# A change to a kernel

A Trainium2 kernel in Tile. Each change is traced through the code before it is run; then its result is given, and at the end why.

## The inputs

From the reference program:

~~~python
D_MODEL = 1024
BATCH = 1
SEQ = 2048
DEPTH = 1
ATT_HEADS = 8
ATT_KV_HEADS = 2
ATT_HEAD_DIM = 128
ATT_GROUP = ATT_HEADS // ATT_KV_HEADS
ROPE_THETA = 500000.0
ROPE_FRACTION = 4
IDX_HEADS = 4
IDX_DIM = 64
TOPK_MAX = 256
Q_BLOCK = 128
SSM_EXPAND = 2
SSM_D_INNER = SSM_EXPAND * D_MODEL
SSM_HEAD_DIM = 64
SSM_HEADS = SSM_D_INNER // SSM_HEAD_DIM
SSM_GROUPS = 4
SSM_STATE = 128
SSM_CONV = 4
SSM_CHUNK = 128
N_BRANCHES = 2
EPS = 1e-6
ATT_Q_DIM = ATT_HEADS * ATT_HEAD_DIM
ATT_KV_DIM = ATT_KV_HEADS * ATT_HEAD_DIM
ATT_ROT_DIM = ATT_HEAD_DIM // ROPE_FRACTION
IDX_ROT_DIM = IDX_DIM // ROPE_FRACTION
SSM_CONV_DIM = SSM_D_INNER + 2 * SSM_GROUPS * SSM_STATE
IN_SPLITS = (ATT_Q_DIM, ATT_KV_DIM, ATT_KV_DIM, ATT_Q_DIM, IDX_HEADS * IDX_DIM, IDX_DIM, IDX_HEADS,
             SSM_D_INNER, SSM_CONV_DIM, SSM_HEADS, N_BRANCHES * D_MODEL)
IN_DIM = sum(IN_SPLITS)
kernel_name = "hybrid_dsa_mamba2_gated_block"
_drawn_inputs = setup_inputs
def setup_inputs(seed: int = 0) -> dict:
    key = jax.random.key(seed)
    ks = jax.random.split(key, 24)
    nrm = jax.random.normal
    f32 = jnp.float32
    dt0 = jnp.exp(jax.random.uniform(ks[14], (DEPTH, SSM_HEADS), dtype=f32)
                  * (np.log(0.1) - np.log(0.001)) + np.log(0.001))
    return {
        "x": nrm(ks[0], (BATCH, SEQ, D_MODEL), f32),
        "c": nrm(ks[1], (BATCH, D_MODEL), f32),
        "positions": jnp.broadcast_to(jnp.arange(SEQ, dtype=jnp.int32)[None, :], (BATCH, SEQ)),
        "ada_w": nrm(ks[2], (DEPTH, D_MODEL, 3 * D_MODEL), f32) * (0.5 * D_MODEL ** -0.5),
        "ada_b": nrm(ks[3], (DEPTH, 3 * D_MODEL), f32) * 0.01,
        "norm_g": 1.0 + 0.1 * nrm(ks[4], (DEPTH, D_MODEL), f32),
        "w_in": nrm(ks[5], (DEPTH, D_MODEL, IN_DIM), f32) * D_MODEL ** -0.5,
        "q_norm_g": 1.0 + 0.1 * nrm(ks[6], (DEPTH, ATT_HEAD_DIM), f32),
        "k_norm_g": 1.0 + 0.1 * nrm(ks[7], (DEPTH, ATT_HEAD_DIM), f32),
        "idx_k_ln_g": 1.0 + 0.1 * nrm(ks[8], (DEPTH, IDX_DIM), f32),
        "idx_k_ln_b": 0.01 * nrm(ks[9], (DEPTH, IDX_DIM), f32),
        "conv_w": nrm(ks[10], (DEPTH, SSM_CONV, SSM_CONV_DIM), f32) * SSM_CONV ** -0.5,
        "conv_b": 0.01 * nrm(ks[11], (DEPTH, SSM_CONV_DIM), f32),
        "dt_bias": dt0 + jnp.log(-jnp.expm1(-dt0)),
        "a_log": jnp.log(jax.random.uniform(ks[12], (DEPTH, SSM_HEADS), f32, 1.0, 16.0)),
        "d_skip": 1.0 + 0.1 * nrm(ks[13], (DEPTH, SSM_HEADS), f32),
        "ssm_norm_g": 1.0 + 0.1 * nrm(ks[15], (DEPTH, SSM_D_INNER), f32),
        "w_branch_att": nrm(ks[16], (DEPTH, ATT_Q_DIM, D_MODEL), f32) * ATT_Q_DIM ** -0.5,
        "w_branch_ssm": nrm(ks[17], (DEPTH, SSM_D_INNER, D_MODEL), f32) * SSM_D_INNER ** -0.5,
        "w_out": nrm(ks[18], (DEPTH, D_MODEL, D_MODEL), f32) * D_MODEL ** -0.5,
    }
def setup_inputs(seed=0):
    import zlib
    import numpy as np
    out = dict(_drawn_inputs(seed))
    spreads = {}
    factors = {'ada_b': 8.0,
     'q_norm_g': 8.0,
     'k_norm_g': 8.0,
     'idx_k_ln_g': 8.0,
     'idx_k_ln_b': 42.59,
     'conv_b': 8.0,
     'd_skip': 5.792,
     'ssm_norm_g': 3.251}
    for name, (base, spread) in spreads.items():
        noise = np.random.default_rng([zlib.crc32(name.encode()), seed]).standard_normal(out[name].shape)
        drawn = base * np.exp(spread * noise) if base else spread * noise
        out[name] = jnp.asarray(drawn.astype(out[name].dtype))
    for name, factor in factors.items():
        out[name] = (out[name] * factor).astype(out[name].dtype)
    return out
~~~

## The kernel

This version passes the check below. Parts that the changes do not touch are left out, as marked.

~~~python
import math
from contextlib import ExitStack
import numpy as _np
import concourse.bass as bass
import concourse.tile as tile
from concourse import mybir
import concourse._compat as _compat
def _warn_once_fixed(msg, *args, **kwargs):
    pass
_compat.warn_once_per_call_stack = _warn_once_fixed
_compat.log.warn_once_per_call_stack = _warn_once_fixed
try:
# ... lines 13 to 22 left out
OP = mybir.AluOpType
# ... lines 24 to 26 left out
P = 128
# ... lines 28 to 33 left out
ID = 64
IDX_HALF = 8
SH = 32
SG = 4
SP = 64
EPS = 1e-6
THETA = 500000.0
BIG = 1e30
LOWEST = -3.0e38
C_Q, C_K, C_V, C_ZA = 0, 1024, 1280, 1536
C_QI, C_DT, C_G = 2560, 8004, 8036
C_ZS, C_X, C_B, C_C = 2884, 4932, 6980, 7492
def inv_freq(rot):
    return _np.power(_np.float32(THETA), -(_np.arange(0, rot, 2, dtype=_np.float32) / _np.float32(rot))).astype(_np.float32)
RATE_B = 0.4
# ... lines 49 to 63 stand in the diff
        self.S = a["x"].shape[1]
        self.HT = self.S // 2
        self.NT = self.S // P
        self.topk = min(256, self.S // 4)
        self.dram = ctx.enter_context(tc.tile_pool(name="scratch", bufs=1, space=DRAM))
        self.const = ctx.enter_context(tc.tile_pool(name="const", bufs=1))
# ... lines 70 to 76 stand in the diff
            try:
                r = next(self.bg[0])
                if r == 0:
                    break
                self.credit -= r
            except StopIteration:
                self.bg.pop(0)
        self.later = self.tc.cur_priority
        self.tc.cur_priority = main
    def drain(self, key=None):
        while self.bg and (key is None or key not in self.done):
            try:
                if next(self.bg[0]) == 0:
                    raise RuntimeError("background work waits for what never comes")
            except StopIteration:
                self.bg.pop(0)
    def banks(self, ctx, name, side="left", **bufs):
        pool = ctx.enter_context(self.tc.tile_pool(name=name, bufs=1, space=PSUM, side=side))
# ... lines 95 to 101 left out
        t.matmul(ps, sh, mh, start=start, stop=False)
        t.matmul(ps, sl, mh, start=False, stop=False)
        t.matmul(ps, sh, ml, start=False, stop=stop)
    def rsqrt(self, pool, v, n, eps=EPS, scale=1.0):
        nc = self.nc
        w = pool.tile([P, n], F32, name="rs_w", tag="rs_w", bufs=2)
        i = pool.tile([P, n], I32, name="rs_i", tag="rs_i", bufs=2)
        y = pool.tile([P, n], F32, name="rs_y", tag="rs_y", bufs=3)
        s = pool.tile([P, n], F32, name="rs_s", tag="rs_s", bufs=2)
        nc.vector.tensor_scalar(w, v, scale, eps, op0=OP.mult, op1=OP.add)
        nc.vector.tensor_scalar(i, w.bitcast(I32), 1, None, op0=OP.logical_shift_right)
        nc.vector.tensor_scalar(y.bitcast(I32), i, -1.0, 1597463007.0, op0=OP.mult, op1=OP.add)
        for _ in range(3):
            nc.vector.tensor_tensor(s, y, y, op=OP.mult)
            nc.vector.scalar_tensor_tensor(s, s, -0.5, w, op0=OP.mult, op1=OP.mult)
            nc.vector.scalar_tensor_tensor(y, s, 1.5, y, op0=OP.add, op1=OP.mult)
        return y
    def consts(self):
# ... lines 120 to 139 left out
        cp = tmp.enter_context(self.tc.tile_pool(name="cols", bufs=1))
# ... lines 141 to 163 left out
        nc.scalar.activation(self.sc, self.ca[:, 0:8], AF.Silu)
        def bcast(name, ap, n):
            t = c.tile([P, n], F32, name=name)
            nc.scalar.dma_start(t, ap.to_broadcast([P, n]))
# ... lines 168 to 175 left out
    def rope_tables(self):
        nc, c, NT = self.nc, self.const, self.NT
        nf = ROPE_HALF + IDX_HALF
        with self.tc.tile_pool(name="rope", bufs=1) as p:
            inv = p.tile([P, nf], F32, name="inv")
            for i, v in enumerate(list(inv_freq(2 * ROPE_HALF)) + list(inv_freq(2 * IDX_HALF))):
# ... lines 182 to 210 left out
    def mod_cols(self, pool, part):
        nc = self.nc
        acc = pool.tile([P, D], F32, name="adacc", tag="adacc", bufs=2)
        for k in range(KC):
            w = pool.tile([P, D], F32, name="adaw", tag="adaw", bufs=6)
            nc.sync.dma_start(w, self.a["ada_w"][0, k * P:(k + 1) * P, part * D:(part + 1) * D])
# ... lines 217 to 220 left out
        ps = self.bank("mm")
# ... lines 222 to 224 left out
    def modulation(self, pool):
# ... lines 226 to 228 left out
        for part in range(2):
            ps = self.mod_cols(pool, part)
            b = self.ca[:, 16 + 8 * part:24 + 8 * part]
            if part == 0:
# ... lines 233 to 238 left out
        ps = self.mod_cols(pool, 2)
# ... lines 240 to 246 left out
    def x_pair(self, row):
# ... lines 248 to 250 left out
        ss = p.tile([P, 2], F32, name="ss", bufs=2)
        for t in range(2):
            junk = p.tile([P, 512], F32, name="h", bufs=2)
            nc.scalar.activation(junk.bitcast(U8)[:, 0:D], x[:, t], AF.Square, accum_out=ss[:, t:t + 1])
        r = self.rsqrt(p, ss, 2, scale=1.0 / D)
# ... lines 256 to 258 left out
    def h_steps(self, h, x, half, tags):
# ... lines 260 to 262 left out
        for k in range(0, KC, 2):
# ... lines 264 to 269 left out
            for j in range(2):
                nc.scalar.activation(e[:, j], ps[:, j * 256:(j + 1) * 256], AF.Identity,
                                     bias=self.shift[:, k + j:k + j + 1], scale=self.amp[:, k + j:k + j + 1])
            nc.vector.tensor_copy(hi[:, k:k + 2, cs], e)
            nc.vector.tensor_tensor(lo[:, k:k + 2, cs], e, hi[:, k:k + 2, cs].bitcast(F32), op=OP.subtract)
            yield
    def h_new(self):
        sbs = self.HT // 512
        return tuple(self.hpool.tile([P, KC, 512], F32R, name=n, tag=n, bufs=sbs) for n in ("h_hi", "h_lo"))
    def h_gen(self, s, row, tags):
        x = [self.x_pair(row)]
        yield
        h = self.h_new()
        for half in range(2):
            if len(x) < 2 and half == 2 - self.xb:
                x.append(self.x_pair(row + 256))
            yield from self.h_steps(h, x[half], half, tags)
        self.h[s] = h
    def split_w(self, raw, cols=512):
# ... lines 289 to 292 left out
        self.w_eng.tensor_tensor(lo[:, :cols], raw[:, :cols], hi[:, :cols].bitcast(F32), op=OP.subtract)
        return hi, lo
    def w_tok(self, segs):
        cols = sum(n for _, n in segs)
        res = []
        for k in range(KC):
# ... lines 299 to 304 left out
            res.append((hi[:, :cols], lo[:, :cols]))
        return res
    def w_strip(self, c0):
        res = []
        w = self.a["w_in"][0].rearrange("(k p) c -> p k c", p=P)
        for j in range(2):
# ... lines 311 to 313 left out
            for k in range(4):
                res.append((hi[:, k * P:(k + 1) * P], lo[:, k * P:(k + 1) * P]))
# ... lines 316 to 318 left out
        ps = self.bank("mm")
# ... lines 320 to 325 left out
        ps = self.bank("mm")
# ... lines 327 to 330 left out
    def rope(self, pool, x1, x2, t0, nt, half, heads):
# ... lines 332 to 334 left out
        cos = self.cos[:, t0:t0 + nt, None, o:o + half].to_broadcast(sh)
        sin = self.sin[:, t0:t0 + nt, None, o:o + half].to_broadcast(sh)
# ... lines 337 to 342 left out
        nc.vector.tensor_tensor(x1, t[0], t[1], op=OP.subtract)
        nc.vector.tensor_tensor(x2, t[2], t[3], op=OP.add)
    def indexer_inputs(self, hf, w, g, beside):
        nc, p = self.nc, self.work
        nt = self.HT // P
        if hf not in self.dt:
            self.dt[hf] = self.const.tile([P, nt, SH], F32, name=f"dt{hf}")
        if True:
            t0 = hf * nt + 4 * g
            e = p.tile([P, 4, 324], F32, name="ie", bufs=1)
            for i in range(4):
# ... lines 354 to 356 left out
                for _ in range(2):
# ... lines 358 to 363 left out
            qd = self.dram.tile([4 * P, 256], F32, name=f"qi{hf}_{g}")
# ... lines 365 to 373 left out
            nc.vector.tensor_tensor(k, e[:, :, 256:320], mu[:, :, None].to_broadcast([P, 4, ID]), op=OP.subtract)
# ... lines 375 to 377 left out
            r = self.rsqrt(p, var, 4, scale=1.0 / ID)
            nc.vector.tensor_tensor(k, k, r[:, :, None].to_broadcast([P, 4, ID]), op=OP.mult)
            nc.vector.tensor_tensor(k, k, self.lng[:, None, :].to_broadcast([P, 4, ID]), op=OP.mult)
            nc.vector.tensor_tensor(k, k, self.lnb[:, None, :].to_broadcast([P, 4, ID]), op=OP.add)
# ... lines 382 to 391 left out
            nc.vector.tensor_tensor(self.kk[64:128, cs], ps[64:128], h[64:128].bitcast(F32), op=OP.subtract)
    def pieces(self, n):
        res, o = [], 0
        while n - o > 0:
# ... lines 396 to 398 left out
            res.append((o, m))
            o += m
        return res
    def index_scores(self, b, sc):
        nc, p = self.nc, self.spool
# ... lines 404 to 408 left out
        ps = self.bank("tr")
# ... lines 410 to 414 left out
        nc.vector.tensor_tensor(ql, ps, qh.bitcast(F32), op=OP.subtract)
        for o, m in self.pieces(n):
            for h in range(IH):
# ... lines 418 to 422 left out
                nc.scalar.activation(r[:, :m], s[:, :m], AF.Relu)
# ... lines 424 to 429 left out
            yield m * 4e-3 + 0.3
        nc.vector.tensor_tensor(sc[:, n - P:n], sc[:, n - P:n], self.keep, op=OP.min)
    def scores_of(self, blocks, tag):
        buf = self.spool.tile([P, 2048], F32, name="score" + tag, bufs=1)
        sc, o = [], 0
        for b in blocks:
            sc.append(buf[:, o:o + (b + 1) * P])
            o += (b + 1) * P
            yield from self.index_scores(b, sc[-1])
        return sc
    def small(self, n, dt, name):
        return self.spool.tile([P, n], dt, name=name, bufs=2)
    def count(self, sc, thr, op, cnt):
        for i, x in enumerate(sc):
            n = x.shape[1]
            junk = self.spool.tile([P, 2048], U8, name="junk", bufs=1)
            t = thr if isinstance(thr, float) else thr[:, i:i + 1]
            self.nc.vector.tensor_scalar(junk[:, :n], x, t, 0.0, op0=op, op1=OP.add, accum_out=cnt[:, i:i + 1])
    def search_exact(self, sc):
# ... lines 449 to 452 left out
        nc.vector.tensor_scalar(T, cnt, k - 0.5, 1.0, op0=OP.is_ge, op1=OP.subtract)
        yield
        for bit in range(30, -1, -1):
# ... lines 456 to 459 left out
            yield
        return T
    def search_sign(self, sc):
# ... lines 463 to 466 left out
        for i, x in enumerate(sc):
            nc.vector.memset(lim[:, i:i + 1], float(x.shape[1]) - 2 * k + 0.5)
        def signs(thr):
            for i, x in enumerate(sc):
                n = x.shape[1]
                junk = self.spool.tile([P, 2048], I8, name="sjunk", bufs=1)
                nc.scalar.activation(junk[:, :n], x, AF.Sign, scale=-1.0, bias=thr[:, i:i + 1],
# ... lines 474 to 477 left out
        nc.vector.tensor_scalar(T, acc, 1.0, None, op0=OP.subtract)
        yield
        for bit in range(30, -1, -1):
# ... lines 481 to 484 left out
            yield
# ... lines 486 to 494 left out
        nc.vector.tensor_tensor(hi, hi, c, op=OP.subtract)
# ... lines 496 to 507 left out
        yield
        return T
    def choose(self, blocks, sc, T):
        nc, p = self.nc, self.spool
# ... lines 512 to 516 left out
        yield 2.3
        for i, b in enumerate(blocks):
            prev = None
            t1 = tf[:, i:i + 1]
            for o in range(0, (b + 1) * P, 512):
# ... lines 522 to 525 left out
                self.done.add(f"mask{b}" if o + m == (b + 1) * P else None)
# ... lines 527 to 534 left out
                yield 3.2
    def select(self, bd, ba):
        sd = yield from self.scores_of(bd, "d")
        sa = yield from self.scores_of(ba, "a")
        runs = [self.search_exact(sd)]
        cost = sum(x.shape[1] for x in sd) * 1.05e-3 + 0.14 * len(sd) + 0.3
        if ba:
            runs.append(self.search_sign(sa))
            cost += 0.3
        T = [None, None]
        live = [0, 1][:len(runs)]
        while live:
            for r in list(live):
                try:
                    next(runs[r])
                except StopIteration as e:
                    T[r] = e.value
                    live.remove(r)
            yield cost
        yield from self.choose(bd, sd, T[0])
        if ba:
            yield from self.choose(ba, sa, T[1])
    def qk_norm(self, src, t0, nt, heads, g):
        nc, p = self.nc, self.work
        ss = p.tile([P, nt * heads], F32, name="qss", tag="qss", bufs=2)
        xh = src.rearrange("p t (h d) -> p t h d", d=HD)
        for t in range(nt):
            for h in range(heads):
                junk = p.tile([P, HD], BF16, name="qjunk", tag="qjunk", bufs=1)
                nc.scalar.activation(junk, xh[:, t, h], AF.Square, accum_out=ss[:, t * heads + h:t * heads + h + 1])
        r = self.rsqrt(p, ss, nt * heads, scale=1.0 / HD)
# ... lines 566 to 570 left out
    def kv(self, hf):
        nc, p = self.nc, self.work
        nt = self.HT // P
        w = self.w_tok([(C_K, 512)])
        for t in range(0, nt, 2):
# ... lines 576 to 579 left out
            for i in range(2):
                ps = self.proj_tok(w, t + i)
                nc.scalar.copy(ke[:, i], ps[:, 0:256])
                nc.scalar.copy(vh[:, i], ps[:, 256:512])
                nc.vector.tensor_tensor(vl[:, i], ps[:, 256:512], vh[:, i].bitcast(F32), op=OP.subtract)
            for d, s in ((self.v_hi[hf], vh), (self.v_lo[hf], vl)):
                nc.scalar.dma_start(d[t * P:(t + 2) * P].rearrange("(t p) c -> p t c", p=P), s.bitcast(F32))
            self.qk_norm(ke, t0, 2, 2, self.kg)
            for h in range(2):
                pt = self.bank("tr")
                for i in range(2):
                    nc.tensor.transpose(pt[:, i * P:(i + 1) * P], ke[:, i, h * HD:(h + 1) * HD], self.ident)
                kh = p.tile([P, 256], F32R, name="kh", bufs=1)
                kl = p.tile([P, 256], F32R, name="kl", bufs=1)
                nc.scalar.copy(kh, pt[:, :256])
# ... lines 595 to 601 stand in the diff
        for c in range(2):
            w = self.w_tok([(C_Q + 512 * c, 512)])
            for t in range(0, nt, 2):
                qe = p.tile([P, 2, 512], F32, name="qe", bufs=2)
                for i in range(2):
                    ps = self.proj_tok(w, t + i)
                    nc.scalar.copy(qe[:, i], ps)
# ... lines 609 to 615 stand in the diff
        for c in range(4):
            w = self.w_tok([(C_ZS + 512 * c, 512)])
            for t in range(nt):
                ps = self.proj_tok(w, t)
# ... lines 620 to 631 stand in the diff
            for s in range(self.HT // 512):
                unit(self.proj_strip(w, s), s, *args)
    def strip_block(self, jobs, ws, s, beside=iter(())):
        for (_, unit, args), w in zip(jobs, ws):
            unit(self.proj_strip(w, s), s, *args)
            for _ in range(-(-10 // len(jobs))):
# ... lines 638 to 649 stand in the diff
        xr = p.tile([P, 515], F32, name="xr", bufs=2)
        halo = self.halo[:, j]
        if hf == 0 and s == 0:
            nc.vector.memset(xr[:, 0:3], 0.0)
        else:
            nc.vector.tensor_copy(xr[:, 0:3], halo)
        nc.scalar.copy(xr[:, 3:515], ps)
        if not (hf == 1 and s == sbs - 1):
            nc.vector.tensor_copy(halo, xr[:, 512:515])
        y = p.tile([P, 512], F32, name="cv", bufs=2)
        nc.vector.tensor_scalar(y, xr[:, 0:512], self.cb[:, j:j + 1], self.cb[:, 96 + j:97 + j], op0=OP.mult, op1=OP.add)
        for k in range(1, 4):
            nc.vector.scalar_tensor_tensor(y, xr[:, k:k + 512], self.cb[:, 24 * k + j:24 * k + j + 1], y, op0=OP.mult,
                                           op1=OP.add)
        nc.scalar.activation(y, y, AF.Silu)
        tk = slice(s * 512, (s + 1) * 512)
        if j >= 16:
            d, jj = (self.bT[hf], j - 16) if j < 20 else (self.cT[hf], j - 20)
            nc.scalar.dma_start(d[jj * P:(jj + 1) * P, tk], y)
        if j < 20:
            pt = self.bank("tr")
            for i in range(4):
                nc.tensor.transpose(pt[:, i * P:(i + 1) * P], y[:, i * P:(i + 1) * P], self.ident)
            e = p.tile([P, 512], F32, name="ev", tag="ev", bufs=2)
            nc.scalar.copy(e, pt)
# ... lines 675 to 681 stand in the diff
        m = nt * SH
        with self.tc.tile_pool(name=f"dts{hf}", bufs=1, side="right") as p:
            x = self.dt[hf].rearrange("p t h -> p (t h)")
            u = p.tile([P, m], F32, name="u")
            z = p.tile([P, m], F32, name="z")
            z2 = p.tile([P, m], F32, name="z2")
            nc.scalar.activation(u, x, AF.Abs)
            nc.scalar.activation(u, u, AF.Exp, scale=-1.0)
            nc.vector.tensor_scalar(z, u, 2.0, None, op0=OP.add)
            nc.vector.reciprocal(z, z)
            nc.vector.tensor_tensor(z, z, u, op=OP.mult)
            nc.vector.tensor_tensor(z2, z, z, op=OP.mult)
            nc.vector.tensor_scalar(u, z2, 1.0 / 17, 1.0 / 15, op0=OP.mult, op1=OP.add)
            for k in (13, 11, 9, 7, 5, 3, 1):
                nc.vector.tensor_tensor(u, u, z2, op=OP.mult)
# ... lines 697 to 699 left out
            if hf == 0:
                nc.scalar.activation(self.neg_a, self.neg_a, AF.Exp)
                nc.vector.tensor_scalar(self.neg_a, self.neg_a, -1.0, None, op0=OP.mult)
            adt = p.tile([P, nt, SH], F32, name="adt")
            nc.vector.tensor_tensor(adt, self.dt[hf], self.neg_a[:, None, :].to_broadcast([P, nt, SH]), op=OP.mult)
# ... lines 705 to 707 left out
            ac = c.tile([P, nt, SH], F32, name="acum", tag="acum", bufs=1)
            acf = ac.rearrange("p t h -> p (t h)")
            nc.vector.tensor_copy(acf, ps[:, :m])
            ps = self.bank("bg")
            nc.tensor.matmul(ps[:, :m], self.ones, adt, start=True, stop=True)
            ea = c.tile([P, nt, SH], F32, name="ea", tag="ea", bufs=1)
            cd = c.tile([P, nt, SH], F32, name="cd", tag="cd", bufs=1)
            dd = c.tile([P, nt, SH], F32, name="dd", tag="dd", bufs=1)
            nc.scalar.activation(ea.rearrange("p t h -> p (t h)"), acf, AF.Exp)
            nc.scalar.activation(cd.rearrange("p t h -> p (t h)"), ps[:, :m], AF.Exp)
            ddf = dd.rearrange("p t h -> p (t h)")
            nc.vector.tensor_tensor(ddf, ps[:, :m], acf, op=OP.subtract)
            nc.vector.tensor_scalar(ddf, ddf, 0.0, None, op0=OP.min)
            nc.scalar.activation(ddf, ddf, AF.Exp)
            self.sv[hf] = (ac, ea, cd, dd)
            for o in range(0, m, P):
                pt = self.bank("tr")
                nc.tensor.transpose(pt[:, :P], acf[:, o:o + P], self.ident)
# ... lines 726 to 748 stand in the diff
        b3 = [P, 8, SP]
        def spread(v):
            return v[:, :, None].to_broadcast(b3)
        def heads(v):
            return v.rearrange("p (h d) -> p h d", h=8)
        e = p.tile([P, 8, P], F32, name="se", bufs=3)
        r0 = c * SH + 8 * g
        nc.sync.dma_start(e, self.acT[hf][r0:r0 + 8].rearrange("h l -> (h l)")[None, :].to_broadcast([P, 8 * P]).rearrange(
            "p (h l) -> p h l", h=8))
        bT, cT, bt = (p.tile([P, P], F32, name=n, bufs=2) for n in ("bT", "cT", "bt"))
        nc.sync.dma_start(bT, self.bT[hf][gs, tk])
        nc.sync.dma_start(cT, self.cT[hf][gs, tk])
        nc.sync.dma_start(bt, self.bt[hf][tk, gs])
        x = p.tile([P, 512], F32, name="sx", bufs=2)
        z = p.tile([P, 512], F32, name="sz", bufs=2)
        nc.sync.dma_start(x, self.xs[hf][tk, g * 512:(g + 1) * 512])
        nc.sync.dma_start(z, self.zs[hf][tk, g * 512:(g + 1) * 512])
        ch, cl, bh, bl = (p.tile([P, P], F32R, name=n, bufs=2) for n in ("ch", "cl", "bh", "bl"))
        for s, h, l in ((cT, ch, cl), (bt, bh, bl)):
# ... lines 768 to 780 stand in the diff
        y = p.tile([P, 512], F32, name="sy", bufs=5)
        if not first:
            sh = p.tile([P, 512], F32R, name="sth", tag="shi", bufs=2)
            sl = p.tile([P, 512], F32R, name="stl", tag="slo", bufs=2)
            nc.scalar.copy(sh, st)
            nc.gpsimd.tensor_tensor(sl, st, sh.bitcast(F32), op=OP.subtract)
            yo = self.bank("bg")
            self.mm3(yo, ch, cl, sh, sl, True, True)
            nc.vector.tensor_tensor(heads(y), heads(yo), spread(ea[:, c, hs]), op=OP.mult)
        yd = self.bank("bg")
        for h in range(8):
            nc.tensor.matmul(yd[:, h * SP:(h + 1) * SP], e[:, h], xt[:, h * SP:(h + 1) * SP], start=True, stop=True)
        nc.gpsimd.tensor_tensor(heads(x), heads(x), spread(self.dsk[:, hs]), op=OP.mult)
        if not first:
            nc.vector.tensor_tensor(x, x, y, op=OP.add)
        nc.vector.tensor_tensor(y, yd, x, op=OP.add)
        if not last:
# ... lines 798 to 800 left out
            nc.gpsimd.tensor_tensor(heads(xw), heads(xt), spread(ds[:, c, hs]), op=OP.mult)
            nc.scalar.copy(xh, xw)
            nc.vector.tensor_tensor(xl, xw, xh.bitcast(F32), op=OP.subtract)
            ns = self.bank("bg")
            self.mm3(ns, bh, bl, xh, xl, True, True)
            if first:
                nc.vector.tensor_copy(st, ns)
            else:
                nc.gpsimd.tensor_tensor(heads(st), heads(st), spread(cd[:, c, hs]), op=OP.mult)
                nc.vector.tensor_tensor(st, st, ns, op=OP.add)
        nc.vector.tensor_tensor(y, y, z, op=OP.mult)
        nc.scalar.activation(z, y, AF.Square, accum_out=ss)
        return y
    def ssd_out(self, hf, c, g, y, r):
        nc, p = self.nc, self.ssd_pool
        tk = slice(c * P, (c + 1) * P)
        nc.vector.tensor_scalar(y, y, r, None, op0=OP.mult)
        pt = self.bank("tr")
        for k in range(4):
            nc.tensor.transpose(pt[:, k * P:(k + 1) * P], y[:, k * P:(k + 1) * P], self.ident)
        yt = p.tile([P, 512], F32, name="yt", tag="slo", bufs=2)
        nc.scalar.copy(yt, pt)
        nc.scalar.dma_start(self.yT[hf][g * 512:(g + 1) * 512, tk].rearrange("(k c) l -> c k l", c=P),
                            yt.rearrange("p (k l) -> p k l", k=4))
    def load_kv(self, g):
        nc, HT, nt = self.nc, self.HT, self.HT // P
        p = self.apool
        res = {}
        for n, src in (("kT_hi", self.k_hi), ("kT_lo", self.k_lo)):
            res[n] = [p.tile([P, HT], F32R, name=f"{n}{hf}") for hf in range(2)]
# ... lines 831 to 838 left out
    def key_pieces(self, n):
        HT = self.HT
        res = [(0, o, o, m) for o, m in self.pieces(min(n, HT))]
        if n > HT:
            res += [(1, o, HT + o, m) for o, m in self.pieces(n - HT)]
        return res
    def att_prep(self, g, b, kv):
        nc, p = self.nc, self.apool
        nt = self.HT // P
        hf, t = divmod(b, nt)
# ... lines 849 to 863 left out
        nc.vector.tensor_tensor(ql, pt, qh.bitcast(F32), op=OP.subtract)
        z = p.tile([P, 512], F32, name="az", bufs=2)
        nc.sync.dma_start(z.rearrange("p (h l) -> p h l", h=4),
                          self.za[hf][g * 512:(g + 1) * 512, tk].rearrange("(h d) l -> d h l", d=HD))
        sums = p.tile([P, 4], F32, name="asum", bufs=2)
        return dict(g=g, b=b, kv=kv, hf=hf, n=n, tk=tk, mask=mask, qh=qh, ql=ql, z=z, sums=sums, pr=[])
    def att_scores(self, u):
# ... lines 871 to 873 left out
        for i in range(4):
# ... lines 875 to 877 left out
            for j, (kh, ko, o, m) in enumerate(pcs):
# ... lines 879 to 881 left out
                nc.vector.tensor_tensor_reduce(s[:, o:o + m], sp[:, :m], u["mask"][:, o:o + m], scale=HD ** -0.5,
                                               scalar=-3.4e38, op0=OP.add, op1=OP.max, accum_out=mx[:, j:j + 1])
                if j < len(pcs) - 1:
                    yield
            nm = p.tile([P, 1], F32, name="anm", bufs=2)
            nc.vector.tensor_reduce(nm, mx[:, :len(pcs)], axis=AX.X, op=OP.max, negate=True)
            nc.scalar.activation(s, s, AF.Exp, bias=nm, accum_out=u["sums"][:, i:i + 1])
            u["pr"].append(s)
            yield
    def att_values(self, u):
        nc, p = self.nc, self.apool
        nt = self.HT // P
# ... lines 894 to 897 left out
        for i in range(4):
            nc.tensor.transpose(rb[:, i * P:(i + 1) * P], sums[:, i:i + 1].to_broadcast([P, P]), self.ident)
# ... lines 900 to 902 left out
        def turned(j):
# ... lines 904 to 909 left out
            nc.vector.tensor_tensor(pl, pt, ph.bitcast(F32), op=OP.subtract)
            return ph, pl
        ahead = turned(0)
        for j in range(b + 1):
# ... lines 914 to 918 left out
            yield
# ... lines 920 to 922 left out
    def attention(self):
        todo = [(g, b) for g in range(2) for b in ORDER(self.NT)]
# ... lines 925 to 930 left out
                self.drain(f"mask{b}")
            u = self.att_prep(g, b, kv[g])
            return u, self.att_scores(u), 4 * len(self.key_pieces(u["n"]))
        u, sc, steps = start(0)
        for _ in sc:
            pass
        for k in range(len(todo)):
            if k == len(todo) - 3:
                self.done.add("att")
            if k + 1 < len(todo):
                nxt, sc, steps = start(k + 1)
            else:
                sc, steps = iter(()), 0
            done, chunks = 0, todo[k][1] + 1
            for j, _ in enumerate(self.att_values(u)):
# ... lines 946 to 952 stand in the diff
    def prep_w(self, pool, tag, bufs, src, g=None):
        nc, p = self.nc, pool
        raw = p.tile([P, 512], F32, name="bw", tag="bw", bufs=2)
        nc.sync.dma_start(raw, src)
        hi = p.tile([P, 512], F32R, name=tag + "h", tag=tag + "h", bufs=bufs)
        lo = p.tile([P, 512], F32R, name=tag + "l", tag=tag + "l", bufs=bufs)
        if g is None:
            nc.scalar.copy(hi, raw)
            nc.vector.tensor_tensor(lo, raw, hi.bitcast(F32), op=OP.subtract)
        else:
            nc.scalar.activation(hi, raw, AF.Copy, scale=g)
            nc.vector.scalar_tensor_tensor(lo, raw, g, hi.bitcast(F32), op0=OP.mult, op1=OP.subtract)
        return hi, lo
    def w_early(self, mh, k):
        return self.prep_w(self.wa, "wa", 8, self.a["w_branch_att"][0, k * P:(k + 1) * P, mh * 512:(mh + 1) * 512])
# ... lines 968 to 973 left out
    def split_m(self, src, shape=None):
# ... lines 975 to 980 left out
        nc.vector.tensor_tensor(lo, raw, hi.bitcast(F32), op=OP.subtract)
        return hi, lo
    def branches(self):
        nc, p = self.nc, self.tp
        sbs = self.S // 512
        sb_h = self.HT // 512
        early = self.early
        late = [self.w_late(0, k) for k in range(16)]
        for mh in range(2):
            for s in range(sbs):
                hf, ls = divmod(s, sb_h)
                tk = slice(ls * 512, (ls + 1) * 512)
                mg = [None] * 4
                nxt_e, nxt_l = [], []
                for br, (nk, ws) in enumerate(((8, early), (16, late))):
                    acc = [self.bank(f"br{i}") for i in range(4)]
                    for k in range(nk):
                        h, l = self.split_m((self.oT if br == 0 else self.yT)[hf][k * P:(k + 1) * P, tk])
                        for i in range(4):
                            cs = slice(i * P, (i + 1) * P)
                            self.mm3(acc[i], ws[k][0][:, cs], ws[k][1][:, cs], h, l, k == 0, k == nk - 1)
                        if s == sbs - 1 and br == 1 and k % 2 == 1:
                            nxt_e.append(self.w_early(1, k // 2) if mh == 0 else self.w_last(0, k // 2))
                    for i in range(4):
# ... lines 1005 to 1010 stand in the diff
                        else:
                            nc.vector.tensor_tensor(g, acc[i], g, op=OP.mult)
                            o = p.tile([P, 512], F32, name="mo", bufs=2)
                            nc.vector.tensor_tensor(o, g, mg[i], op=OP.add)
                            r0 = mh * 512 + i * P
                            nc.scalar.dma_start(self.mT[s][r0:r0 + P], o)
            early = nxt_e
            late = [self.w_late(1, k) for k in range(16)] if mh == 0 else [self.w_last(1, k) for k in range(8)]
        self.ws = [early, late]
    def output(self):
        nc, p = self.nc, self.tp
        gate = p.tile([P, D], F32, name="gate")
        nc.sync.dma_start(gate, self.gate_d.to_broadcast([P, D]))
        for t in range(self.NT):
# ... lines 1025 to 1032 left out
                y = p.tile([P, 512], F32, name="mo", bufs=2)
                ps = self.bank(f"br{2 * (t % 2) + c}")
                for k in range(KC):
                    h, l = m[k // 4]
                    ks = slice((k % 4) * P, (k % 4 + 1) * P)
                    w = self.ws[c][k]
                    self.mm3(ps, h[:, ks], l[:, ks], w[0], w[1], k == 0, k == KC - 1)
                nc.vector.tensor_tensor(y, ps, gate[:, cs], op=OP.mult)
                nc.vector.tensor_tensor(y, y, x, op=OP.add)
                nc.scalar.dma_start(self.out[0, t * P:(t + 1) * P, cs], y)
    def wait(self, *keys):
        while not all(k in self.done for k in keys):
            yield 0
    def phase_bg(self):
        tc = self.tc
# ... lines 1048 to 1063 stand in the diff
        for k in range(8):
            self.early.append(self.w_early(0, k))
            yield 2.0
    def batches(self, blocks):
        left, res = sorted(blocks, reverse=True), []
        while left:
            g, room = [], 16
            for b in list(left):
                if b + 1 <= room:
                    g.append(b)
                    room -= b + 1
                    left.remove(b)
            res.append(g)
        return res
    def run(self):
        nc, tc, S, HT = self.nc, self.tc, self.S, self.HT
        nt = HT // P
        d = self.dram.tile
        self.qi, self.dt, self.sv = {}, {}, {}
        h2 = range(2)
        self.q = [d([HT, D], F32, name=f"q{i}") for i in h2]
        self.k_hi = [d([2, HD, HT], F32, name=f"khi{i}") for i in h2]
        self.k_lo = [d([2, HD, HT], F32, name=f"klo{i}") for i in h2]
        self.v_hi = [d([HT, 256], F32, name=f"vhi{i}") for i in h2]
        self.v_lo = [d([HT, 256], F32, name=f"vlo{i}") for i in h2]
        self.za = [d([D, HT], F32, name=f"za{i}") for i in h2]
        self.gt = [d([2 * D, HT], F32, name=f"gt{i}") for i in h2]
        self.zs = [d([HT, 2 * D], F32, name=f"zs{i}") for i in h2]
        self.xs = [d([HT, 2 * D], F32, name=f"xs{i}") for i in h2]
        self.bT = [d([512, HT], F32, name=f"bT{i}") for i in h2]
        self.cT = [d([512, HT], F32, name=f"cT{i}") for i in h2]
        self.bt = [d([HT, 512], F32, name=f"bt{i}") for i in h2]
        self.acT = [d([nt * SH, P], F32, name=f"acT{i}") for i in h2]
        self.oT = [d([D, HT], F32, name=f"oT{i}") for i in h2]
# ... lines 1098 to 1105 stand in the diff
        kkp = self.ctx.enter_context(tc.tile_pool(name="kkp", bufs=1, side="right"))
        with ExitStack() as st:
            self.banks(st, "ps_mm", mm=2)
            self.consts()
            self.wix = self.const.tile([P, self.NT, IH], F32, name="wix")
            self.halo = self.const.tile([P, 24, 3], F32, name="halo")
            self.state = self.const.tile([P, SG, 512], F32, name="state")
            self.gb = self.const.tile([P, KC], F32, name="gb")
            nc.vector.tensor_copy(self.gb, self.cb[:, 120:128])
            self.gate_d = self.dram.tile([1, D], F32, name="gate_d")
            self.h = [None] * (HT // 512)
            self.hpool = st.enter_context(tc.tile_pool(name="hpool", bufs=1))
            self.wpool = st.enter_context(tc.tile_pool(name="wpool", bufs=1))
            self.wb = 8
            self.w_eng = nc.gpsimd
            self.bg.append(self.phase_bg())
            self.kk = kkp.tile([P, S], F32R, name="kk")
            with tc.tile_pool(name="idx", bufs=1) as self.work, tc.tile_pool(name="xn", bufs=1) as self.xpool, \
                    tc.tile_pool(name="ada", bufs=1, side="right") as ada:
                self.xb = 2
                blocks = [(hf, s) for hf in (1, 0) for s in range(HT // 512)]
                gens = [self.h_gen(s, hf * HT + s * 512, ("tr", "bg")) for hf, s in blocks]
                next(gens[0])
                self.modulation(ada)
                w = self.w_tok([(C_QI, 324), (C_DT, 32)])
                self.rope_tables()
                for _ in gens[0]:
                    pass
                for i, (hf, s) in enumerate(blocks):
                    nxt = gens[i + 1] if i + 1 < len(blocks) else iter(())
                    self.indexer_inputs(hf, w, s, nxt)
                    for _ in nxt:
                        pass
                self.mod_gate(ada)
            self.done.add("idx")
            def qkv(hf):
# ... lines 1142 to 1160 stand in the diff
                    next(gens[1])
# ... lines 1162 to 1173 stand in the diff
            self.banks(st, "ps_att", **ATT_PS)
            self.turns = TURNS
            self.apool = st.enter_context(tc.tile_pool(name="att", bufs=1))
            self.attention()
            self.drain()
        banks.close()
        self.banks(self.ctx, "ps_end", br0=2, br1=2, br2=2, br3=2)
        self.wbp = self.ctx.enter_context(tc.tile_pool(name="wb", bufs=1))
        self.tp = self.ctx.enter_context(tc.tile_pool(name="tail", bufs=1))
        self.branches()
        self.output()
_INS = ['x', 'c', 'positions', 'ada_w', 'ada_b', 'norm_g', 'w_in', 'q_norm_g', 'k_norm_g', 'idx_k_ln_g', 'idx_k_ln_b',
        'conv_w', 'conv_b', 'dt_bias', 'a_log', 'd_skip', 'ssm_norm_g', 'w_branch_att', 'w_branch_ssm', 'w_out']
TC = dict(schedule_with_timeline_sim=True)
def build(nc, tc, aps, out):
    with ExitStack() as ctx:
        Layer(ctx, tc, aps, out).run()
def kernel(**inputs):
    import concourse.bacc as _bacc
    from concourse.bass_utils import run_bass_kernel_spmd as _run
    nc = _bacc.Bacc("TRN2", target_bir_lowering=False, num_devices=1)
    arrays, aps = {}, {}
    for name in _INS:
        v = _np.ascontiguousarray(inputs[name])
        arrays[f"in_{name}_dram"] = v
        aps[name] = nc.dram_tensor(f"in_{name}_dram", v.shape, mybir.dt.from_np(v.dtype), kind="ExternalInput").ap()
    shape = inputs["x"].shape
    out = nc.dram_tensor("out_0_dram", shape, F32, kind="ExternalOutput").ap()
# ... lines 1202 to 1205 left out
~~~

## The check

Each version is built for the chip and then run in the instruction-level simulator with its race detector on. The run must end, and the outputs must be finite and agree with the reference within bounds. A version can fail by a data race, a semaphore race, a deadlock, NaN or inf, wrong values, a read of memory that it has not written, or a refusal by the build. The simulator fills memory that was never written with NaN and refuses most reads of bytes that still belong to an earlier tile. Tile gives a tile its slot at its first write; tiles of one tag take their slots in the order in which the code first writes them, while other ready work may be reordered; a deadlock over slots is found when the kernel is built.

## Change 1, to the kernel above

~~~diff
--- before.py
+++ after.py
@@ -49,15 +49,16 @@
 ATT_PS = dict(ao=1, tx=1)
 TURNS = ["tr", "tr", "tx"]
 RA = 1.1
-ORDER = lambda n: [x for i in range(n//2) for x in (n-1-i,i)]
+ORDER = lambda n: list(range(n))
 LAG = -200
-RQ = 10.4
-RK = 10.0
-RX = 5.6
-RZ = 5.2
-RG = 5.2
-RATE = 0.75
-CUT = 3
+PK = (4.0, 4.0)
+PQ = (3.8, 3.8)
+PX = (1.9, 1.9)
+PZ = (3.9, 3.9)
+PA = (3.9, 3.9)
+PG = (3.9, 3.9)
+PT = 0.85
+WE = "vector"
 class Layer:
     def __init__(self, ctx, tc, a, out):
         self.ctx, self.tc, self.nc, self.a, self.out = ctx, tc, tc.nc, a, out
@@ -70,7 +71,7 @@
         self.bg, self.credit, self.done, self.ps = [], 0.0, set(), {}
         self.later = 0
     def pump(self, us):
-        self.credit = min(self.credit + us, 40.0)
+        self.credit = min(self.credit + us * self.scale, 40.0)
         main = self.tc.cur_priority
         self.tc.cur_priority = max(self.later, main + LAG)
         while self.credit > 0 and self.bg:
@@ -595,7 +596,7 @@
                 nc.vector.tensor_tensor(kl, pt[:, :256], kh.bitcast(F32), op=OP.subtract)
                 nc.scalar.dma_start(self.k_hi[hf][h, :, t * P:(t + 2) * P], kh.bitcast(F32))
                 nc.scalar.dma_start(self.k_lo[hf][h, :, t * P:(t + 2) * P], kl.bitcast(F32))
-            self.pump(RK * self.rate - 4.5)
+            self.pump(PK[hf])
     def queries(self, hf):
         nc, p = self.nc, self.work
         nt = self.HT // P
@@ -609,7 +610,7 @@
                 self.qk_norm(qe, hf * nt + t, 2, 4, self.qg)
                 nc.scalar.dma_start(self.q[hf][t * P:(t + 2) * P, c * 512:(c + 1) * 512].rearrange(
                     "(t p) c -> p t c", p=P), qe)
-                self.pump(RQ * self.rate - 4.0)
+                self.pump(PQ[hf])
     def z_ssm(self, hf):
         nc, p = self.nc, self.work
         nt = self.HT // P
@@ -620,12 +621,13 @@
                 e = p.tile([P, 512], F32, name="ev", tag="ev", bufs=2)
                 nc.scalar.activation(e, ps, AF.Silu)
                 nc.scalar.dma_start(self.zs[hf][t * P:(t + 1) * P, c * 512:(c + 1) * 512], e)
-                self.pump(RZ * self.rate)
+                self.pump(PZ[hf])
     def strip_jobs(self, hf, kind):
         if kind == "xbc":
             return [(C_X + j * P, self.xbc_unit, (hf, j)) for j in range(24)]
-        return ([(C_ZA + j * P, self.gate_unit, (hf, j, AF.Silu, self.za[hf])) for j in range(8)] +
-                [(C_G + j * P, self.gate_unit, (hf, j, AF.Sigmoid, self.gt[hf])) for j in range(16)])
+        if kind == "z":
+            return [(C_ZA + j * P, self.plain_unit, (j, AF.Silu, self.za[hf], PA[hf])) for j in range(8)]
+        return [(C_G + j * P, self.plain_unit, (j, AF.Copy, self.gt[hf], PG[hf])) for j in range(16)]
     def strips(self, jobs):
         for c0, unit, args in jobs:
             w = self.w_strip(c0)
@@ -638,12 +640,12 @@
                 next(beside, None)
         for _ in beside:
             pass
-    def gate_unit(self, ps, s, hf, j, func, dst):
+    def plain_unit(self, ps, s, j, func, dst, us):
         nc, p = self.nc, self.work
         e = p.tile([P, 512], F32, name="ev", tag="ev", bufs=2)
         nc.scalar.activation(e, ps, func)
         nc.scalar.dma_start(dst[j * P:(j + 1) * P, s * 512:(s + 1) * 512], e)
-        self.pump(RG * self.rate)
+        self.pump(us)
     def xbc_unit(self, ps, s, hf, j):
         nc, p = self.nc, self.work
         sbs = self.HT // 512
@@ -675,7 +677,7 @@
             d, jj = (self.xs[hf], j) if j < 16 else (self.bt[hf], j - 16)
             nc.scalar.dma_start(d[tk, jj * P:(jj + 1) * P].rearrange("(t p) c -> p t c", p=P),
                                 e.rearrange("p (t c) -> p t c", t=4))
-        self.pump(RX * self.rate - 2.3)
+        self.pump(PX[hf])
     def ssd_scalars(self, hf):
         nc, c = self.nc, self.const
         nt = self.HT // P
@@ -726,23 +728,22 @@
                 e = p.tile([P, P], F32, name="ae", bufs=2)
                 nc.vector.tensor_copy(e, pt[:, :P])
                 nc.sync.dma_start(self.acT[hf][o:o + P], e)
-    def ssd(self, hf):
-        nt = self.HT // P
-        for c in range(nt):
-            first = hf == 0 and c == 0
-            last = hf == 1 and c == nt - 1
-            ss = self.ssd_pool.tile([P, SG], F32, name="sss", bufs=2)
-            ys = []
-            for g in range(SG):
-                ys.append(self.ssd_group(hf, c, g, first, last, ss[:, g:g + 1]))
-                yield 6.2
-            r = self.rsqrt(self.ssd_pool, ss, SG, scale=1.0 / 512)
-            for g in range(SG):
-                self.ssd_out(hf, c, g, ys[g], r[:, g:g + 1])
-            yield 2.4
+            nc.vector.tensor_scalar(acf, acf, -1.0, None, op0=OP.mult)
+    def ssd_chunk(self, hf, c):
+        first = hf == 0 and c == 0
+        last = hf == 1 and c == self.HT // P - 1
+        ss = self.ssd_pool.tile([P, SG], F32, name="sss", bufs=2)
+        ys = []
+        for g in range(SG):
+            ys.append(self.ssd_group(hf, c, g, first, last, ss[:, g:g + 1]))
+            yield 6.2
+        r = self.rsqrt(self.ssd_pool, ss, SG, scale=1.0 / 512)
+        for g in range(SG):
+            self.ssd_out(hf, c, g, ys[g], r[:, g:g + 1])
+        yield 2.4
     def ssd_group(self, hf, c, g, first, last, ss):
         nc, p = self.nc, self.ssd_pool
-        ac, ea, cd, ds = self.sv[hf]
+        nac, ea, cd, ds = self.sv[hf]
         tk = slice(c * P, (c + 1) * P)
         hs = slice(8 * g, 8 * g + 8)
         gs = slice(g * P, (g + 1) * P)
@@ -768,13 +769,12 @@
             nc.scalar.copy(h, s)
             nc.gpsimd.tensor_tensor(l, s, h.bitcast(F32), op=OP.subtract)
         for h in range(8):
-            nc.scalar.activation(e[:, h], e[:, h], AF.Relu, bias=ac[:, c, 8 * g + h:8 * g + h + 1], scale=-1.0)
-        nc.scalar.activation(e, e, AF.Exp, scale=-1.0)
+            nc.scalar.activation(e[:, h], e[:, h], AF.Exp, bias=nac[:, c, 8 * g + h:8 * g + h + 1])
         ps = self.bank("bg")
         nc.tensor.matmul(ps[:, :P], bT, cT, start=True, stop=True)
         cbm = p.tile([P, P], F32, name="cbm", bufs=2)
         nc.vector.tensor_tensor(cbm, ps[:, :P], self.tri, op=OP.mult)
-        nc.vector.tensor_tensor(e, e, cbm[:, None, :].to_broadcast([P, 8, P]), op=OP.mult)
+        nc.vector.scalar_tensor_tensor(e, e, 1.0, cbm[:, None, :].to_broadcast([P, 8, P]), op0=OP.min, op1=OP.mult)
         xt = p.tile([P, 512], F32, name="sxt", bufs=1)
         nc.gpsimd.tensor_tensor(heads(xt), heads(x), spread(self.dt[hf][:, c, hs]), op=OP.mult)
         st = self.state[:, g]
@@ -946,7 +946,7 @@
                 while done * chunks < steps * (j + 1):
                     next(sc, None)
                     done += 1
-                self.pump(RA * self.rate)
+                self.pump(PT)
             for _ in sc:
                 pass
             u = nxt
@@ -1005,6 +1005,7 @@
                         m0 = br * D + mh * 512 + i * P
                         g = p.tile([P, 512], F32, name="bg", bufs=4)
                         nc.sync.dma_start(g, self.gt[hf][m0:m0 + P, tk])
+                        nc.scalar.activation(g, g, AF.Sigmoid)
                         if br == 0:
                             mg[i] = p.tile([P, 512], F32, name=f"mg{i}", bufs=1)
                             nc.vector.tensor_tensor(mg[i], acc[i], g, op=OP.mult)
@@ -1048,16 +1049,24 @@
         yield from self.wait("idx")
         groups = self.batches(list(self.mask))
         rounds = [(groups[i], groups[i + 1] if i + 1 < len(groups) else []) for i in range(0, len(groups), 2)]
-        cut = CUT
-        for hf, part in enumerate((rounds[:cut], rounds[cut:])):
-            with tc.tile_pool(name=f"search{hf}", bufs=1, side="right") as self.spool:
-                for bd, ba in part:
-                    yield from self.select(bd, ba)
-            yield from self.wait(f"ssm{hf}")
-            self.ssd_scalars(hf)
-            yield 8.0
-            with tc.tile_pool(name=f"ssd{hf}", bufs=1, side="right") as self.ssd_pool:
-                yield from self.ssd(hf)
+        chunks = [(hf, c) for hf in range(2) for c in range(self.HT // P)]
+        def ssd_now():
+            return chunks and f"ssm{chunks[0][0]}" in self.done and (self.prefer == "ssd" or not rounds)
+        while rounds or chunks:
+            if ssd_now():
+                hf = chunks[0][0]
+                if chunks[0][1] == 0:
+                    self.ssd_scalars(hf)
+                    yield 8.0
+                with tc.tile_pool(name=f"ssd{hf}_{chunks[0][1]}", bufs=1, side="right") as self.ssd_pool:
+                    while ssd_now() and chunks[0][0] == hf:
+                        yield from self.ssd_chunk(*chunks.pop(0))
+            elif rounds:
+                with tc.tile_pool(name=f"search{len(rounds)}", bufs=1, side="right") as self.spool:
+                    while rounds and not ssd_now():
+                        yield from self.select(*rounds.pop(0))
+            else:
+                yield 0
         yield from self.wait("att")
         self.wa = self.outer.enter_context(tc.tile_pool(name="wa", bufs=1, side="right"))
         self.early = []
@@ -1098,8 +1107,8 @@
         self.yT = [d([2 * D, HT], F32, name=f"yT{i}") for i in h2]
         self.mT = [d([D, 512], F32, name=f"mT{i}") for i in range(S // 512)]
         self.mask = {b: d([P, (b + 1) * P], BF16, name=f"mask{b}") for b in range(self.NT) if (b + 1) * P > self.topk}
-        self.rate = RATE
         self.turn = 2
+        self.scale = 1.0
         banks = ExitStack()
         self.banks(banks, "ps_bg", side="right", tr=2, bg=4)
         self.outer = self.ctx
@@ -1142,19 +1151,23 @@
                 with tc.tile_pool(name=f"qkv{hf}", bufs=1) as self.work:
                     self.kv(hf)
                     self.queries(hf)
+            self.prefer = "search"
             qkv(0)
             with tc.tile_pool(name="strips0", bufs=1) as self.work:
                 self.strips(self.strip_jobs(0, "xbc"))
                 self.z_ssm(0)
                 self.done.add("ssm0")
+                self.strips(self.strip_jobs(0, "z"))
+                self.prefer = "ssd"
                 left, right = self.strip_jobs(0, "gate"), self.strip_jobs(1, "xbc")
                 n = self.turn
                 self.strips(left[:-n])
+                self.prefer = "search"
                 with tc.tile_pool(name="xn1", bufs=1) as self.xpool:
                     self.xb = 1
                     gens = [self.h_gen(i, HT + i * 512, ("tr",)) for i in range(2)]
                     next(gens[0])
-                    rate, self.rate = self.rate, RATE_B
+                    self.scale = RATE_B
                     wl, left = [self.w_strip(j[0]) for j in left[-n:]], left[-n:]
                     self.strip_block(left, wl, 0)
                     self.strip_block(left, wl, 1, gens[0])
@@ -1162,12 +1175,14 @@
                     wr = [self.w_strip(j[0]) for j in right[:n]]
                     self.strip_block(right[:n], wr, 0, gens[1])
                 self.strip_block(right[:n], wr, 1)
-                self.rate = rate
+                self.scale = 1.0
                 self.strips(right[n:])
                 self.z_ssm(1)
                 self.done.add("ssm1")
+                self.strips(self.strip_jobs(1, "z"))
+            self.prefer = "ssd"
             qkv(1)
-            self.w_eng = nc.vector
+            self.w_eng = getattr(nc, WE)
             with tc.tile_pool(name="strips1", bufs=1) as self.work:
                 self.strips(self.strip_jobs(1, "gate"))
         with ExitStack() as st:
~~~

### Trace

1. The diff, hunk by hunk.
- Constants: `ORDER` becomes ascending; `RQ..RATE`, `CUT` are replaced by `PK..PG`, `PT`, `WE`.
- `pump`: credit is `us * self.scale`.
- `kv`, `queries`, `z_ssm`, `xbc_unit`, `attention`: new pump amounts only.
- `strip_jobs`/`plain_unit`: "gate" splits into "z" (8 jobs, Silu, `za`) and "gate" (16 jobs, `AF.Copy`, `gt`); tag `ev`.
- `ssd_scalars`: `acf` (tag `acum`, bufs=1) is negated in place after the transposes.
- `ssd` becomes `ssd_chunk`, one chunk per call.
- `ssd_group`: Relu plus Exp on `e` (`se`, [P, 8, P]) become one Exp per head with bias `nac`; the product with `cbm` gains `min` with 1.0.
- `branches`: Sigmoid on `g` (tag `bg`, SBUF) after the load.
- `phase_bg`: search rounds and SSD chunks interleave by `self.prefer`; pools open and close on the right side.
- `run`: `self.rate` gone, `self.scale`, `self.prefer` set; two "z" strip calls; `w_eng` by `getattr`.

2. Names. Are `self.scale` and `self.prefer` set before they are read? `self.scale = 1.0` stands before `self.bg.append(self.phase_bg())`. `ssd_now` reads `self.prefer` only after `"ssm0" in self.done`, and `self.prefer = "search"` precedes `qkv(0)`. Every printed use of `self.rate` is removed in the diff. `getattr(nc, "vector")` is the old engine. Closed by these assignments.

3. Negation of `acf`. Readers before it: `activation(ea, acf, Exp)`, `tensor_tensor(ddf, ps, acf, subtract)` and the two transposes (m = 8 × 32 = 256, o = 0, 128). All are traced before `tensor_scalar(acf, acf, -1.0, ...)`, so Tile tracks the write-after-read on the tile. `acT` keeps the un-negated cumulative sum. `self.sv[hf]` holds the same tile, now read as `nac`, and in `ssd_group` only as the bias. Its VectorE neighbour is the copy into `ae`, another tile; one SBUF input. The sign is consistent.

4. What `e` holds. The DMA broadcasts `acT[hf][r0:r0 + 8]` over all partitions, so `e[p, h, l] = ac[l, h]`, and the bias is per partition, `ac[p, h]` before, `-ac[p, h]` now. In `matmul(yd, e[:, h], xt...)` the partition of `e` is contracted, so p is the source token and l the output token. The matmul that forms `ac` is in lines left out; `ea = exp(acf)` and `ddf = total - acf` fit only an inclusive running sum of `adt = dt * neg_a`, which is negative and falls with the token index.

Old code: `Relu(-e + ac[p])`, then `Exp(scale=-1.0)`, gives exp(min(0, ac[l] − ac[p])). The argument of Exp is never positive.

New code: `activation(e[:, h], e[:, h], AF.Exp, bias=nac[...])` gives exp(ac[l] − ac[p]) with no clamp. For l ≥ p the argument is ≤ 0, as before. For l < p it is positive, the sum of dt·A over tokens l+1..p, largest at l = 0, p = 127: 127 terms.

5. Does that argument pass 88.7, where fp32 exp overflows (ln 3.4e38)? `neg_a = -exp(a_log)`, so A is uniform in 1 to 16 over 32 heads. dt is softplus of the projection plus `dt_bias`, with dt0 log-uniform in 0.001 to 0.1. The projection has about unit variance (`w_in` scaled by D^-0.5 on a normalised h), which lifts the mean of dt to about 1.5 × dt0 for small dt0.
- dt0 = 0.01, A = 8: mean dt 0.016, 127 × 0.016 × 8 = 16, finite.
- dt0 = 0.05, A = 12: mean dt about 0.075, 127 × 0.075 × 12 = 114, over the limit.
- dt0 = 0.1, A = 16: mean dt about 0.15, 127 × 0.15 × 16 = 305, far over.

The condition is mean dt × A > 0.70, about dt0 × A > 0.47. For A = 16 this needs dt0 > 0.029 (27 % of the log range), for A = 12 dt0 > 0.039 (20 %), for A = 8 dt0 > 0.059 (11 %), for A < 4.7 never. Averaged over A that is about 12 % a head; no such head among 32 has a chance of 0.88^32, under 2 %. So some head exceeds 88.7 in chunk (0, 0) and in each later chunk through (1, 7), and the Exp writes +inf into `e`. The Trainium skill, "ScalarE: Activation LUTs", says exp overflows for far positive arguments.

6. Does the next line remove it? `scalar_tensor_tensor(e, e, 1.0, cbm..., op0=OP.min, op1=OP.mult)` computes min(e, 1) × cbm. min(+inf, 1) = 1, and `cbm = ps * tri` is zero on the masked side, so `e` is finite again and equals the old value; no inf × 0 forms. The output would match. The inf still stands in the SBUF tile `e` between the two instructions: written by ScalarE, read by VectorE as the first input. That is an inf on the way, met on every schedule, since it depends on the data alone. Both inputs of the new instruction start at partition 0 and lie in SBUF, so the operand form is legal.

7. Gates. `plain_unit` with `AF.Copy` stores raw logits to `gt[hf][j*P:(j+1)*P]`, j = 0..15; `branches` reads `gt[hf][m0:m0 + P]` with m0 up to 1024 + 512 + 384 = 1920, and applies Sigmoid once, in place, before `tensor_tensor(mg[i], acc[i], g)`. "gate" runs for hf = 0 (`left`) and hf = 1 (`strips1`). `za[0]` and `za[1]` each get a "z" call. `proj_strip` uses `self.h`: the "z" call for half 0 precedes the `h_gen` for `HT + i * 512`, and the call for half 1 follows it. Each half is projected from its own h.

8. `phase_bg` by hand. `self.mask` has b = 2..15, sizes 3..16. `batches`: [15], [14], [13], [12, 2], [11, 3], [10, 4], [9, 5], [8, 6], [7]; nine groups, five rounds, unchanged. Up to `strip_jobs(0, "z")` only rounds run. With `prefer = "ssd"` the search pool closes after its round, `ssd_scalars(0)` runs at chunk 0, and chunks follow in order. A switch back closes the SSD pool only between chunks. `self.state`, `dt` and `sv` live in `const`, so nothing crosses a pool boundary. `ssd_scalars(1)` is traced only once all eight chunks of half 0 are popped, so the bufs=1 tags `acum`, `ea`, `cd`, `dd` have no later reader of the old tile. Pool names `search{len(rounds)}` and `ssd{hf}_{c}` differ at each opening, and one background pool is open at a time.

9. `yield 0` under `drain`. The `else` branch needs no rounds and an unmet `ssm` key; both keys are set before `attention`. With `prefer = "ssd"`, `drain("mask2")` may first trace all remaining chunks, then the rounds, all with non-zero yields, and it stops at its key. `wait("att")` comes only after all masks are done. With ascending `ORDER`, blocks 0 and 1 have no mask; the guard on that `drain` is in lines left out. No raise follows from the printed lines.

10. Space. Right-side pools now open and close at other points of the left-side phases (search beside `qkv(0)` and `strips0`; SSD from `strips0` on). Many tile sizes are left out, so the total cannot be formed. `prefer = "search"` is set before `xn1` opens, yet a chunk in progress may keep the SSD pool open a while beside it; a refusal is possible and not shown.

11. Weighing. Steps 3, 7, 8 and 9 close. A build refusal for space is possible but unsupported. The removal of the Relu clamp is certain in effect: Exp receives arguments well above 88.7 for the strongest heads and writes inf to `e` in the first SSD chunk, although `min` repairs the value one instruction later. The forecast is a failure by inf on the way, at the Exp in `ssd_group` or at its reader; a pass would need only final outputs to be judged.

Verdict before the run: it produces NaN or inf (chance of passing: 24 in 100).

### Result

The version produced NaN or inf.

~~~text
NonfiniteError: dt.float32@se_15474_set+896:[[1024, 128], [1, 128]]_acted has 2747 nonfinite elements, 16.766357421875%
~~~

## Trying a fix

Steps 5 and 6 found this fault. `se_15474_set` is the tile `e`; offset 896 is 7 × 128, so head 7 of a group. The 2747 nonfinite values of 128 × 128, 16.77 %, fit the part with l < p where the unclamped Exp overflows.

~~~diff
--- before.py
+++ after.py
@@ -770,5 +770,6 @@
             nc.gpsimd.tensor_tensor(l, s, h.bitcast(F32), op=OP.subtract)
         for h in range(8):
-            nc.scalar.activation(e[:, h], e[:, h], AF.Exp, bias=nac[:, c, 8 * g + h:8 * g + h + 1])
+            nc.vector.tensor_scalar(e[:, h], e[:, h], nac[:, c, 8 * g + h:8 * g + h + 1], 0.0, op0=OP.add, op1=OP.min)
+        nc.scalar.activation(e, e, AF.Exp)
         ps = self.bank("bg")
         nc.tensor.matmul(ps[:, :P], bT, cT, start=True, stop=True)
~~~

The VectorE line forms min(ac[l] − ac[p], 0), so Exp gets no positive argument and writes at most about 1. The product with `cbm` stays as the change wrote it. No tile, tag or PSUM bank is added; Tile orders the eight writes before the one Exp. The remaining risk is a fault that the early stop hid, in the new interleaving or the gates, or a changed schedule; the trace closes most of these. Chance of passing: 87 in 100.

The patched version passed the check.

The passing run confirms that the clamp before Exp keeps nonfinite values out of `e` and that no other fault follows; the patched version was not run on a chip. The patch removes the inf at the price of part of the change: the add leaves the Exp's `bias` for eight VectorE instructions. By the printed code the value after `op0=OP.min` is the same up to rounding with and without the patch, so the patch likely only quiets the check and repairs no output. `op0=OP.min` with 1.0 stays, though exp(min(x, 0)) hardly needs it. The negation of `acf` is still used.

## Why change 1 failed

The deciding rule comes from the message: a nonfinite result of an activation (`_acted`) stops the run, even in an intermediate tile, so the later `op0=OP.min` with 1.0 comes too late. Before the change, `AF.Relu` ahead of `Exp(scale=-1.0)` kept the argument of Exp at or below 0.

By the code, min(inf, 1) = 1 restores the old value, so likely only the checker objects; this was not run on a chip.

The trace in hindsight. Steps 4 and 5 decided it, and step 6 rightly counted the inf although `min` follows. One figure is loose, in step 5: "about 1.5 × dt0 for small dt0". With unit variance the factor tends to e^0.5 ≈ 1.65 for small dt0 and is about 1.5 only at dt0 of 0.05 to 0.1, where the step's 0.075 and 0.15 use it, so the conclusion stands.

Settled: the build found space (step 10), and the check judges intermediates (step 11). The message does not name the chunk, so "the first SSD chunk" is only likely. Step 4's running sum, step 6's `tri` and step 9's `drain` guard rested on left-out lines. The patched version passed, so no second fault was hidden behind the first.

To carry over. When a change moves a clamp from before an Exp to after it, compute the largest argument over the whole tile, masked entries included, and compare it with 88.7. An inf in the Exp's output fails this check even if the next instruction removes it.
